# A change to a kernel

A Trainium2 kernel in raw Bass. Each change is traced through the code before it is run; then its result is given, and at the end why.

## The inputs

From the reference program:

~~~python
D_MODEL = 1024
BATCH = 1
SEQ = 256
DEPTH = 2
RET_HEADS = 4
RET_DK = 128
RET_DV = 128
FOX_HEADS = 8
FOX_DH = 64
D_FF = 2816
CHUNK = 128
Q_BLOCK = 128
ROPE_BASE = 10000.0
EPS = 1e-6
RET_QK = RET_HEADS * RET_DK
RET_V = RET_HEADS * RET_DV
FOX_W = FOX_HEADS * FOX_DH
IN_SPLITS = (RET_QK, RET_QK, RET_V, RET_V, FOX_W, FOX_W, FOX_W, FOX_HEADS, D_MODEL, D_MODEL)
IN_COLS = sum(IN_SPLITS)
GRID_W = 64
CTX_LEN = 256
HEAD_DIM = 64
A_Q_HEADS = 16
A_KV_HEADS = 4
A_GROUP = A_Q_HEADS // A_KV_HEADS
WINDOW = 128
BLOCK = 128
B_HEADS = D_MODEL // (2 * HEAD_DIM)
N_EXPERTS = 16
N_GROUPS = 4
GROUP_SIZE = N_EXPERTS // N_GROUPS
TOP_K = 2
GROUP_SCORE_K = 2
D_EXPERT = D_MODEL // 2
ROPE_THETA = 10000.0
N_A_LAYERS = (DEPTH + 1) // 2
N_B_LAYERS = DEPTH // 2
DEEPNORM_ALPHA = (2 * DEPTH) ** 0.25
DEEPNORM_BETA = (8 * DEPTH) ** -0.25
LN_EPS = 1e-6
SUBLN_EPS = 1e-5
NEG_INF = -1e30
ATTN_SCALE = HEAD_DIM ** -0.5
F32 = jnp.float32
_drawn_inputs = setup_inputs
def setup_inputs(seed=0):
    out = dict(first_inputs(seed))
    for name, value in second_inputs(seed + 1).items():
        if name != "x":
            out[name + "_2"] = value
    return out
def setup_inputs(seed=0):
    import zlib
    import numpy as np
    out = dict(_drawn_inputs(seed))
    spreads = {}
    factors = {'norm_ffn1': 3.225,
     'ret_norm': 16.758,
     'norm_ffn2': 3.668,
     'b_ada_2': 3.131,
     'sink_a_2': 56.348,
     'lambda_b_2': 6.026,
     'subln_b_2': 124.097,
     'b_forget': 3.361,
     'norm_final': 3.169}
    for name, (base, spread) in spreads.items():
        noise = np.random.default_rng([zlib.crc32(name.encode()), seed]).standard_normal(out[name].shape)
        drawn = base * np.exp(spread * noise) if base else spread * noise
        out[name] = __import__('jax').numpy.asarray(drawn.astype(out[name].dtype))
    for name, factor in factors.items():
        out[name] = (out[name] * factor).astype(out[name].dtype)
    return out
~~~

## The kernel

This version passes the check below. Parts that the changes do not touch are left out, as marked.

~~~python
from contextlib import ExitStack
import numpy as np
import concourse.bass as bass
from concourse import mybir
P = 128
D = 1024
FF = 2816
NE = 16
DE = 512
ALU = mybir.AluOpType
ACT = mybir.ActivationFunctionType
F32 = mybir.dt.float32
# ... lines 13 to 57 left out
class Count:
    def __init__(self, handle, known):
        self.handle, self.known, self.n, self.seen = handle, known, 0, {}
    def up(self, event=None, by=1):
        self.n += by
        if event is not None:
            self.also(event)
        return self.handle, by
    def also(self, event):
        assert event not in self.seen, event
        self.seen[event] = self.n
    def at(self, event):
        return self.handle, (1 if self.known is None else self.known[event])
# ... lines 71 to 75 left out
    def wait_ge(self, handle, value):
        if self.met.get(id(handle), 0) < value:
            self.met[id(handle)] = value
            self.e.wait_ge(handle, value)
class Banks:
    def __init__(self, ids):
        self.ids, self.i = ids, 0
    def take(self):
        self.i += 1
        return self.ids[(self.i - 1) % len(self.ids)]
NRAW = 4
SUB = 1024
NSPLIT = 5
# ... lines 89 to 91 left out
OFF = {"rq": 0, "rk": 512, "rv": 1024, "rg": 1536, "fq": 2048, "fk": 2560, "fv": 3072, "ff": 3584,
# ... lines 93 to 95 left out
def build(nc, A, out, consts, decay, known):
    with ExitStack() as ctx:
# ... lines 98 to 104 left out
        HI = sb("HI", [P, NSPLIT, SUB], F32R)
        LO = sb("LO", [P, NSPLIT, SUB], F32R)
        FR = sb("FR", [P, 8192], F32R)
# ... lines 108 to 119 left out
        PS = [ctx.enter_context(nc.psum_tensor(f"PS{i}", [P, 512], F32)) for i in range(8)]
# ... lines 121 to 124 left out
        hi_done, lo_done = count("weight_hi_done"), count("weight_lo_done")
# ... lines 126 to 137 left out
        C, at = {}, 0
# ... lines 139 to 157 left out
        XTh = FR[:, 0:2048].rearrange("p (k t) -> p k t", k=8)
        XTl = FR[:, 2048:4096].rearrange("p (k t) -> p k t", k=8)
        X4h = FR[:, 0:4096].rearrange("p (k t) -> p k t", k=8)
        X4l = FR[:, 4096:8192].rearrange("p (k t) -> p k t", k=8)
        rs = [stat[:, t:t + 1] for t in range(2)]
# ... lines 163 to 172 left out
        def tile(x, t):
            return x[:, :, t * P:(t + 1) * P]
        def half_of(t, v):
            return t[:, 512 * v:512 * v + 512]
        bank = {}
        freed = [[] for _ in range(8)]
        chunks, parts, of = [], [], {}
# ... lines 180 to 182 left out
        def plan(name, w, k0, nk, c0, ncol, gain, whole=False):
            n, ks, mine = len(chunks), max(1, SUB // ncol), []
            chunks.append((w, k0, nk, c0, ncol, gain))
            for k in range(0, nk, ks):
                mine.append(len(parts))
                if whole:
                    whole_parts.add(len(parts))
                else:
                    splits.append(len(parts))
                parts.append((n, k, min(ks, nk - k)))
            span.append((mine[0], mine[-1]))
            of.setdefault(name, []).extend(mine)
            return mine
        def chunk_ap(n):
            w, k0, nk, c0, ncol, _ = chunks[n]
# ... lines 198 to 203 left out
        def turn_of(m):
            lo, hi = 0, len(splits)
            while lo < hi:
                mid = (lo + hi) // 2
                lo, hi = (mid + 1, hi) if splits[mid] < m else (lo, mid)
            return lo
        def halves_at(m):
            n, _, nk = parts[m]
            i = turn_of(m) % NSPLIT
            return (X[:, i, 0:nk * chunks[n][4]].rearrange("p (k c) -> p k c", k=nk) for X in (HI, LO))
# ... lines 214 to 224 left out
        def chunk_cuts(m):
            n, k, nk = parts[m]
            w, k0, _, _, ncol, gain = chunks[n]
# ... lines 228 to 236 left out
        def hi_parts(e, q, m, most=NSPLIT):
            for _ in range(min(most, until(m) - split_hi[0])):
                i = split_hi[0]
                j = splits[i]
                split_hi[0] += 1
                n = parts[j][0]
                q.wait_ge(raw_in[n % NRAW].handle, 16 * (n // NRAW + 1))
                if i >= NSPLIT:
                    q.wait_ge(*pe.at(f"used {splits[i - NSPLIT]}"))
                for c, g in chunk_cuts(j):
                    e.activation(HI[:, i % NSPLIT, c], raw_of(j)[:, c], ACT.Copy,
                                 scale=1.0 if g is None else g).then_inc(*hi_done.up())
                hi_done.also(j)
        def lo_parts(e, q, m, most=NSPLIT):
            for _ in range(min(most, until_low(m) - split_lo[0])):
                i = split_lo[0]
                j = splits[i]
                split_lo[0] += 1
                q.wait_ge(*hi_done.at(j))
                for c, g in chunk_cuts(j):
                    hi = HI[:, i % NSPLIT, c].bitcast(F32)
                    if g is None:
                        e.tensor_tensor(LO[:, i % NSPLIT, c], raw_of(j)[:, c], hi, ALU.subtract).then_inc(*lo_done.up())
                    else:
                        e.scalar_tensor_tensor(LO[:, i % NSPLIT, c], raw_of(j)[:, c], g, hi, ALU.mult,
                                               ALU.subtract).then_inc(*lo_done.up())
                lo_done.also(j)
        def load_chunks(e, q, m, end=None):
            while sent[0] < len(chunks):
                n = sent[0]
                if n == end:
                    return
                if any(b <= first_part(n) and b > m for b in edge):
                    return
                if n >= NRAW:
                    j = last_part(n - NRAW)
                    if j in whole_parts:
                        if j >= m:
                            return
                        q.wait_ge(*pe.at(f"used {j}"))
                    else:
                        if turn_of(j) >= until_low(m):
                            return
                        q.wait_ge(*lo_done.at(j))
                sent[0] += 1
                _, _, nk, _, ncol, _ = chunks[n]
                raw = RAW[:, n % NRAW, 0:nk * ncol].rearrange("p (k c) -> p k c", k=nk)
                e.dma_start(raw, chunk_ap(n)).then_inc(*raw_in[n % NRAW].up(by=16))
# ... lines 285 to 288 left out
        def pe_bank(q, name, rot):
            b = bank[name] = rot.take()
            return b
        def pe_free(q, b):
            for c, event in freed[b]:
                q.wait_ge(*c.at(event))
        def pe_gemm(e, q, name, w, k0, nk, c0, ncol, xh, xl, tiles, banks, first, last, gain=None):
            for m in plan(name, w, k0, nk, c0, ncol, gain):
                _, k, kk = parts[m]
                hi, lo = halves_at(m)
                q.wait_ge(*lo_done.at(m))
                for i, t in enumerate(tiles):
# ... lines 301 to 304 left out
                    for j in range(kk):
                        h, ll = tile(xh, t)[:, k + j, :], tile(xl, t)[:, k + j, :]
# ... lines 307 to 315 left out
        def pe_proj(e, q, name, w, c0, ncol, xh, xl, tiles, banks, gain=None):
            if ncol > 256:
                pe_gemm(e, q, name, w, 0, 4, c0, ncol, xh[:, 0:4, :], xl[:, 0:4, :], tiles, banks, True, False, gain)
                pe_gemm(e, q, name, w, 4, 4, c0, ncol, xh[:, 4:8, :], xl[:, 4:8, :], tiles, banks, False, True, gain)
            else:
                pe_gemm(e, q, name, w, 0, 8, c0, ncol, xh, xl, tiles, banks, True, True, gain)
        def pe_by_tile(e, q, name, w, c0, xh, xl, tiles, banks, ready, gain=None):
            mine = of.get(name) or [m for k0 in (0, 4) for m in plan(name, w, k0, 4, c0, 512, gain)]
            for i, t in enumerate(tiles):
                ready(t)
                pe_free(q, banks[i])
                for m in mine:
                    n, k, kk = parts[m]
                    hi, lo = halves_at(m)
                    if i == 0:
                        q.wait_ge(*lo_done.at(m))
                    for j in range(kk):
                        r = chunks[n][1] + k + j
                        h, ll, o = tile(xh, t)[:, r, :], tile(xl, t)[:, r, :], PS[banks[i]][:, :]
# ... lines 335 to 357 left out
        def every(src, n, at=0):
# ... lines 359 to 362 left out
        def act_hi(e, q, name, dst, m=4):
            q.wait_ge(*pe.at(name))
            e.activation(dst, turned(name, m), ACT.Copy).then_inc(*act.up(f"{name} hi"))
        def dve_lo(e, q, name, dst, hi, m=4):
            q.wait_ge(*act.at(f"{name} hi"))
            e.tensor_tensor(dst, turned(name, m), hi.bitcast(F32), ALU.subtract).then_inc(*dve.up(f"{name} lo"))
# ... lines 369 to 400 left out
        def act_start(e, q):
            q.wait_ge(*pe.at("gains turned"))
            e.activation(gcol, PS[0][:, 0:48], ACT.Copy).then_inc(*act.up("gains"))
# ... lines 404 to 417 left out
        def act_norm(e, q, s):
# ... lines 419 to 428 left out
            for t in range(2):
# ... lines 430 to 432 left out
                e.activation(HB[:, t, :], XL[:, t, :], ACT.Square, accum_out=rs[t]).then_inc(*act.up(f"{s} sq {t}"))
# ... lines 434 to 438 left out
        def dve_norm(e, q, s):
# ... lines 440 to 448 left out
            for t in range(2):
                q.wait_ge(*act.at(f"{s} sq {t}"))
                e.tensor_scalar(rs[t], rs[t], 1.0 / D, EPS, ALU.mult, ALU.add).then_inc(*dve.up(f"{s} ms {t}"))
        def pool_norm(e, q, s):
            for t in range(2):
                q.wait_ge(*dve.at(f"{s} ms {t}"))
                e.tensor_tensor(rs[t], rs[t], C["half"].to_broadcast([P, 1]), ALU.pow).then_inc(
# ... lines 456 to 463 left out
        def pe_ffn(e, q, f):
# ... lines 465 to 469 left out
            for j in range(7):
# ... lines 471 to 476 left out
                if j < 6:
                    c0, ncol = BLOCKS[j]
                    ba = [pe_bank(q, f"{s} a {j} {t}", rot) for t in range(2)]
                    if j == 0:
                        pe_by_tile(e, q, f"{s} a 0", w_in, c0, XTh, XTl, [0, 1], ba,
                                   lambda t: q.wait_ge(*dve.at(f"{s} xT {t}1 lo")), gain)
# ... lines 483 to 486 left out
                    bb = [pe_bank(q, f"{s} b {j} {t}", rot) for t in range(2)]
# ... lines 488 to 496 left out
        def pe_ffn_out(e, q, s, w_out, j):
# ... lines 498 to 504 left out
            for k0 in range(0, pc // P, 2):
                for m in plan(f"{s} out {j}", w_out, c0 // P + k0, 2, 0, D, None):
                    k = k0 + parts[m][1]
                    hi, lo = halves_at(m)
                    q.wait_ge(*lo_done.at(m))
                    first = j == 0 and k == 0
                    for t in range(2):
                        a, b = tile(gh, t)[:, k, :], tile(gl, t)[:, k, :]
                        for h in range(2):
# ... lines 514 to 516 left out
                            hh, ll = half_of(hi[:, 0, :], h), half_of(lo[:, 0, :], h)
# ... lines 518 to 520 left out
                    x.then_inc(*pe.up(f"used {m}"))
            pe.also(f"{s} out {j}")
        def pe_ffn_end(e, q, s, w_out, c0, gh, gl):
            mine = plan(f"{s} out 5", w_out, c0 // P, 2, 0, D, None)
            for t in range(2):
                for m in mine:
                    hi, lo = halves_at(m)
                    q.wait_ge(*lo_done.at(m))
                    a, b = tile(gh, t)[:, parts[m][1], :], tile(gl, t)[:, parts[m][1], :]
                    for h in range(2):
                        o, hh, ll = PS[4 + 2 * t + h][:, :], half_of(hi[:, 0, :], h), half_of(lo[:, 0, :], h)
# ... lines 532 to 540 left out
        def act_ffn(e, q, f):
            s = f"ffn{f}"
            act_norm(e, q, s)
            for j in range(7):
# ... lines 545 to 550 left out
                if j < 6:
# ... lines 552 to 554 left out
                    for t in range(2):
                        q.wait_ge(*pe.at(f"{s} a {j} {t}"))
                        q.wait_ge(*pool.at(f"{s} rs {t}"))
                        if j > 1:
                            q.wait_ge(*dve.at(f"{s} g {j - 2}1"))
                        e.activation(ffn_s[j % 2][:, t, 0:ncol], PS[bank[f"{s} a {j} {t}"]][:, 0:ncol], ACT.Silu,
                                     scale=rs[t]).then_inc(*act.up(f"{s} silu {j}{t}"))
# ... lines 562 to 625 left out
        def act_cond(e, q):
            q.wait_ge(*const_in.at("all"))
            q.wait_ge(*pe.at("c turned"))
            e.activation(ccol, PS[0][:, 0:16], ACT.Copy).then_inc(*act.up("c"))
            e.activation(csig, PS[0][:, 0:16], ACT.Exp, scale=-1.0).then_inc(*act.up("c exp"))
            for i, n in enumerate(("ident", "cmask", "wmask")):
                e.activation(MK[:, P * i:P * i + P], C[n], ACT.Copy).then_inc(*act.up("masks" if i == 2 else None))
# ... lines 633 to 643 left out
        def pe_ada(e, q, s, groups):
            for l, g in groups:
                b = 5
                for k in range(8):
                    for m in plan(f"ada {l}{g}{k}", ("w_ada_2", l), k, 1, 2048 * g, 2048, None, whole=True):
# ... lines 649 to 656 left out
                        x.then_inc(*pe.up(f"used {m}"))
# ... lines 658 to 660 left out
        def act_ada(e, q, s, groups, stage, stage_free):
            for i, (l, g) in enumerate(groups):
# ... lines 663 to 680 left out
                mod_out[v].also(f"mod {l}{g}")
        def dve_ada(e, q, s, groups, stage):
            for l, g in groups:
                v = side[l, g]
                for k in range(8):
                    if s not in SPLIT_FROM:
                        lo_parts(e, q, of[f"ada {l}{g}{k}"][0])
                    yield
# ... lines 689 to 691 left out
        def sp_ada(e, q, s, groups):
            for l, g in groups:
                for k in range(8):
                    for m in of[f"ada {l}{g}{k}"]:
                        load_chunks(e, q, m)
        M_FILL = [[(0, 0), (0, 1)], [(0, 2), (1, 1)]]
# ... lines 698 to 703 stand in the diff
         m_ct0, m_ct1) = carve(*[1024] * 7, 512, 512, 512, 512, 512, 512, 512, 256, 256, 2048, 64, 128, 128)
        m_tok, m_p, m_pt, m_ct, m_ab = [m_tok0, m_tok1], [m_p0, m_p1, m_p2], [m_pt0, m_pt1], [m_ct0, m_ct1], [m_a, m_b]
        lfB = m_lfB.rearrange("p (t h c) -> p t h c", t=2, h=8)
        lfM = GB[:, 0, :].rearrange("p (h c) -> p h c", h=8)
        tri_ones = CN[:, 129:385]
        m_nm, m_ss = stat[:, 64:80], stat[:, 80:96]
        m_e = [p[:, 256 * v:256 * v + 256] for p in m_p for v in range(2)]
# ... lines 711 to 713 left out
        FT = [FR[:, 6144 + 1024 * i:7168 + 1024 * i].rearrange("p (k t) -> p k t", k=4) for i in range(2)]
        MIX_DST = {"rq": m_q, "rk": m_k, "fq": m_fq, "fk": m_fk}
        m_stage = [HB[:, t, 0:512] for t in range(2)]
        def pe_mix(e, q, l):
            s, w, gain = f"mix{l}", ("w_in", l), 2 + l
# ... lines 719 to 724 stand in the diff
                    pe_by_tile(e, q, f"{s} rq", w, OFF[name], XTh, XTl, [0, 1], bb,
                               lambda t: q.wait_ge(*dve.at(f"{s} xT {t}1 lo")), gain)
                else:
                    pe_proj(e, q, f"{s} {name}", w, OFF[name], ncol, XTh, XTl, [0, 1], bb, gain)
                for t in range(2):
                    freed[bb[t]] = [(dve, f"{s} {name} out {t}")] if name in ("rq", "rk") else \
                        [(act, f"{s} {name} out {t}")]
            def narrow():
                m, = plan(f"{s} ff", w, 0, 8, OFF["ff"], 8, gain)
                hi, lo = halves_at(m)
                q.wait_ge(*lo_done.at(m))
                pe_free(q, 4)
                o = PS[4][0:8, 0:256]
                for k in range(8):
                    e.matmul(o, hi[:, k, :], XTh[:, k, :], start=k == 0, stop=False)
                    e.matmul(o, lo[:, k, :], XTh[:, k, :], start=False, stop=False)
                    x = e.matmul(o, hi[:, k, :], XTl[:, k, :], start=False, stop=k == 7)
                x.then_inc(*pe.up(f"{s} ff"))
                pe.also(f"used {m}")
            def turn_narrow():
                q.wait_ge(*act.at(f"{s} ff rows"))
# ... lines 746 to 748 left out
                x.then_inc(*pe.up(f"{s} ff turned"))
                freed[4] = [(dve, f"{s} ff out 1")]
            def turn(name):
                for t in range(2):
                    if name in ("rq", "rk"):
# ... lines 754 to 758 left out
            project("rq")
            project("rk")
            turn("rq")
            project("rv")
            turn("rk")
            project("fv")
            narrow()
            project("fq")
            turn_narrow()
            project("fk")
# ... lines 769 to 775 stand in the diff
                q.wait_ge(*act.at(f"{s} rv out {t}"))
            for h in range(5):
                if h < 4:
                    b = pe_bank(q, f"{s} ret {h}", rot)
                    pe_free(q, b)
                    qq, kk = m_q[:, 256 * h:256 * h + 256], m_k[:, 256 * h:256 * h + 256]
                    e.matmul(PS[b][:, 0:256], kk[:, 0:P], qq, start=True, stop=True)
                    e.matmul(PS[b][:, 256:384], kk[:, P:256], qq[:, P:256], start=True, stop=True).then_inc(
                        *pe.up(f"{s} ret {h}"))
                    freed[b] = [(dve, f"{s} decayed {h}")]
                if h:
                    g, p = h - 1, m_p[(h - 1) % 3]
                    v0, v1 = (half_of(m_v, t)[:, P * g:P * g + P] for t in range(2))
                    if g == 0:
                        pe_free(q, 6)
                        pe_free(q, 7)
# ... lines 792 to 802 left out
            for t in range(2):
                q.wait_ge(*act.at(f"{s} fv out {t}"))
# ... lines 805 to 809 left out
            for i in range(11):
                pair = (2 * i, 2 * i + 1)
                if i < 8:
# ... lines 813 to 815 left out
                    for u in pair:
# ... lines 817 to 819 left out
                        kk = m_fk[o:o + 64, 256 * (h // 2):256 * (h // 2) + 256]
# ... lines 821 to 831 left out
                for _ in range(fills(i)):
                    next(fill, None)
                if 0 <= i - 1 < 8:
                    b, n = rot.take(), 1 + (i - 1) // 4
                    pe_free(q, b)
                    bank[f"{s} pT {i - 1}"] = b
                    for v, u in enumerate((2 * i - 2, 2 * i - 1)):
                        q.wait_ge(*act.at(f"{s} exp {u}"))
                        for k in range(n):
                            x = e.matmul(PS[b][:, (n * v + k) * P:(n * v + k + 1) * P], m_e[u % 6][:, k * P:k * P + P], ident,
# ... lines 842 to 847 stand in the diff
                        if h == 0:
                            pe_free(q, 6 + t)
                        q.wait_ge(*copies(i - 2).at(f"{s} pT in {i - 2}"))
                        for j in range(1 + t):
                            at = P * ((1 + t) * (u % 2) + j)
# ... lines 853 to 857 left out
                if i == 2:
                    turn_out("rT", m_tok[0], dve.at(f"{s} gated 0"), 0)
                if i == 3:
                    turn_out("rT", m_tok[1], dve.at(f"{s} gated 1"), 1)
                if i == 7:
# ... lines 863 to 874 stand in the diff
                    for t in range(2):
                        q.wait_ge(*dve.at(f"{s} {name} {t} lo"))
                    pe_gemm(e, q, f"{s} {wo}{h}", (wo, l), 0, 4, 512 * h, 512, xh, xl, [0, 1], yb, True, True)
                    for t in range(2):
                        freed[yb[t]] = [(dve, f"{s} {go}{h} gated {t}")]
            pe.also(f"{s} branches")
            for t in range(2):
                for g in range(2):
                    q.wait_ge(*dve.at(f"{s} merged {g}{t}"))
                    b = pe_turn(e, q, f"{s} mT {t}{g}", blocks(HB[:, t, :], 4, 4 * g), rot)
                    freed[b] = [(dve, f"{s} mT {t}{g} lo")]
            for h in range(2):
                bb = [pe_bank(q, f"{s} y{h} {t}", rot) for t in range(2)]
                pe_by_tile(e, q, f"{s} y{h}", ("w_out", l), 512 * h, XTh, XTl, [0, 1], bb,
                           lambda t: q.wait_ge(*dve.at(f"{s} mT {t}1 lo")))
                for t in range(2):
                    freed[bb[t]] = [(dve, f"{s} x {t}{h}")]
            pe.also(f"{s} done")
        def act_mix(e, q, l):
# ... lines 894 to 896 left out
            def parts_of(name):
                for m in of[f"{s} {name}"]:
                    hi_parts(e, q, m)
            def turn_in(name):
                for t in range(2):
                    q.wait_ge(*pe.at(f"{s} {name}T {t}"))
                    e.activation(MIX_DST[name].rearrange("p (h c) -> p h c", h=4)[:, :, t * P:t * P + P],
                                 turned(f"{s} {name}T {t}"), ACT.Copy).then_inc(*act.up(f"{s} {name}T {t} in"))
            def keep(name, dst, func, scale):
                for t in range(2):
                    q.wait_ge(*pe.at(f"{s} {name} {t}"))
                    q.wait_ge(*pool.at(f"{s} rs {t}"))
# ... lines 909 to 913 left out
                    e.activation(dst(t), PS[bank[f"{s} {name} {t}"]][:, :], func, scale=scale(t)).then_inc(
                        *act.up(f"{s} {name} out {t}"))
            parts_of("rq")
            parts_of("rk")
            turn_in("rq")
            parts_of("rv")
            turn_in("rk")
            keep("rv", lambda t: half_of(m_v, t), ACT.Copy, lambda t: rs[t])
            parts_of("fv")
            keep("fv", lambda t: half_of(m_fv, t), ACT.Copy, lambda t: rs[t])
            parts_of("ff")
            q.wait_ge(*pe.at(f"{s} ff"))
            e.activation(m_ff, PS[4][0:8, 0:256], ACT.Copy).then_inc(*act.up(f"{s} ff rows"))
            parts_of("fq")
            keep("fq", lambda t: m_tok[t], ACT.Copy, lambda t: stat[:, 2 + t:3 + t])
# ... lines 929 to 935 stand in the diff
                e1 = m_lf[:, 24 * t + 8:24 * t + 16]
                q.wait_ge(*dve.at(f"{s} ff neg {t}"))
                e.activation(e1, e1, ACT.Exp).then_inc(*act.up(f"{s} ff exp {t}"))
            for t in range(2):
                e1, e2 = m_lf[:, 24 * t + 8:24 * t + 16], m_lf[:, 24 * t + 16:24 * t + 24]
# ... lines 941 to 946 stand in the diff
                q.wait_ge(*pe.at(f"{s} fkT {t}"))
                e.activation(m_tok[t], PS[6 + t][:, :], ACT.Copy).then_inc(*act.up(f"{s} ret kept {t}"))
            def turn_hi(name, dst, t):
                act_hi(e, q, f"{s} {name} {t}", tile(dst, t))
            for i in range(11):
                for _ in range(fills(i)):
                    next(fill, None)
                if i >= SPLIT_FROM[s]:
                    hi_parts(e, q, of["ada %d%d7" % M_FILL[l][-1]][0], 1)
                if i < 8:
                    for u in (2 * i, 2 * i + 1):
                        w = P * (1 + u // 8)
                        q.wait_ge(*dve.at(f"{s} nm {u}"))
                        q.wait_ge(*pe.at(f"{s} pT {u // 2 - 3}" if u > 5 else f"{s} ret out 3"))
                        e.activation(m_e[u % 6][:, 0:w], PS[bank[f"{s} qk {u}"]][:, 0:w], ACT.Exp, bias=m_nm[:, u:u + 1],
                                     accum_out=m_ss[:, u:u + 1]).then_inc(*act.up(f"{s} exp {u}"))
                if 0 <= i - 1 < 8 and copies(i - 1) is act:
                    w = 2 * P * (1 + (i - 1) // 4)
                    q.wait_ge(*pe.at(f"{s} pT {i - 1}"))
                    if i > 1:
                        q.wait_ge(*pe.at(f"{s} pv {2 * i - 3}"))
                    e.activation(m_ps[:, 0:w], PS[bank[f"{s} pT {i - 1}"]][:, 0:w], ACT.Copy).then_inc(
# ... lines 969 to 974 stand in the diff
                    turn_hi("rT", RT[0], 1)
                if i == 7:
                    turn_hi("fT", FT[0], 0)
            for _ in fill:
# ... lines 979 to 993 stand in the diff
            q.wait_ge(*pe.at(f"{s} branches"))
            for t in range(2):
                for g in range(2):
                    act_hi(e, q, f"{s} mT {t}{g}", tile(XTh, t)[:, 4 * g:4 * g + 4, :])
            for h in range(2):
                parts_of(f"y{h}")
        def dve_mix(e, q, l):
# ... lines 1001 to 1003 left out
            def parts_of(name):
                for m in of[f"{s} {name}"]:
                    lo_parts(e, q, m)
            for t in range(2):
                q.wait_ge(*pool.at(f"{s} rs {t}"))
                e.tensor_scalar(m_ct[t][:, 0:64], C["cos1"][:, 64 * t:64 * t + 64], rs[t], None, ALU.mult).then_inc(
                    *dve.up())
                e.tensor_scalar(m_ct[t][:, 64:128], C["sin1"][:, 64 * t:64 * t + 64], rs[t], None, ALU.mult).then_inc(
# ... lines 1012 to 1031 left out
            parts_of("rv")
            parts_of("fv")
            parts_of("ff")
            for t in range(2):
                e.tensor_scalar(stat[:, 2 + t:3 + t], rs[t], 0.125, None, ALU.mult).then_inc(*dve.up(f"{s} rq8 {t}"))
            parts_of("fq")
            q.wait_ge(*pe.at(f"{s} ff turned"))
            for t in range(2):
                z, e1, e2 = (m_lf[:, 24 * t + 8 * i:24 * t + 8 * i + 8] for i in range(3))
                e.scalar_tensor_tensor(z, PS[4][:, 16 * t:16 * t + 8], rs[t], bfor[l], ALU.mult, ALU.add).then_inc(
                    *dve.up(f"{s} ff out {t}"))
                q.wait_ge(*dve.last())
                e.tensor_scalar(e1, z, -1.0, None, ALU.mult).then_inc(*dve.up())
# ... lines 1045 to 1051 stand in the diff
                e.tensor_scalar(e1, e1, 1.0, None, ALU.add).then_inc(*dve.up(f"{s} ff one {t}"))
                e.tensor_scalar(z, z, 0.0, None, ALU.min).then_inc(*dve.up(f"{s} ff min {t}"))
            def decay_spread(t):
                z, _, e2 = (m_lf[:, 24 * t + 8 * i:24 * t + 8 * i + 8] for i in range(3))
                q.wait_ge(*dve.at(f"{s} ff min {t}"))
                q.wait_ge(*act.at(f"{s} ff ln {t}"))
# ... lines 1058 to 1063 left out
            for h in range(5):
                if h < 4:
                    p, b = m_p[h % 3], bank[f"{s} ret {h}"]
                    q.wait_ge(*pe.at(f"{s} ret {h}"))
                    if h == 3:
                        q.wait_ge(*pe.at(f"{s} ret out 0"))
                    e.tensor_tensor(p[:, 0:256], PS[b][:, 0:256], dec[:, h, :, :].rearrange("p b c -> p (b c)"),
                                    ALU.mult).then_inc(*dve.up())
                    e.tensor_tensor(p[:, 256:384], PS[b][:, 256:384], dec[:, h, 0, :], ALU.mult).then_inc(
                        *dve.up(f"{s} decayed {h}"))
                if h == 0:
                    decay_one(0)
# ... lines 1076 to 1081 stand in the diff
                sq = HB[:, t, 512:1024]
                q.wait_ge(*act.at(f"{s} ret kept {t}"))
                q.wait_ge(*act.at(f"{s} sq {t}"))
                e.tensor_tensor(sq, m_tok[t], m_tok[t], ALU.mult).then_inc(*dve.up())
                q.wait_ge(*dve.last())
                e.reduce_sum(ss, heads(sq, 4), AX).then_inc(*dve.up(f"{s} ret sq {t}"))
                q.wait_ge(*dve.last())
                e.tensor_scalar(ss, ss, 1.0 / 128, EPS, ALU.mult, ALU.add).then_inc(*dve.up(f"{s} ret ms {t}"))
            def ret_gate(t):
                ss = stat[:, 16 + 4 * t:20 + 4 * t]
                q.wait_ge(*pool.at(f"{s} ret rs {t}"))
# ... lines 1093 to 1095 left out
                q.wait_ge(*pool.at(f"{s} gain {t}"))
                e.tensor_tensor(m_tok[t], m_tok[t], half_of(m_g, t), ALU.mult).then_inc(*dve.up(f"{s} gated {t}"))
            def fox_out(t):
# ... lines 1099 to 1102 left out
                q.wait_ge(*pool.at(f"{s} rk rope 1"))
                e.tensor_tensor(heads(m_ab[t], 8), heads(PS[6 + t][:, :], 8), r.unsqueeze(2).to_broadcast([P, 8, 64]),
                                ALU.mult).then_inc(*dve.up(f"{s} fox {t}"))
            for i in range(11):
# ... lines 1107 to 1132 left out
                if i == 3:
                    dve_lo(e, q, f"{s} rT 1", tile(RT[1], 1), tile(RT[0], 1))
                if i == 7:
                    dve_lo(e, q, f"{s} fT 0", tile(FT[1], 0), tile(FT[0], 0))
            for _ in fill:
# ... lines 1138 to 1144 stand in the diff
                    for t in range(2):
                        m, y = half_of(HB[:, t, :], h), PS[bank[f"{s} {wo}{h} {t}"]][:, :]
                        q.wait_ge(*pe.at(f"{s} {wo}{h} {t}"))
                        q.wait_ge(*act.at(f"{s} {go}{h} sig {t}"))
                        if go == "gr":
                            if h == 0:
# ... lines 1151 to 1157 stand in the diff
                            e.tensor_tensor(m, m, m_ab[t], ALU.add).then_inc(*dve.up(f"{s} merged {h}{t}"))
            for t in range(2):
                for g in range(2):
                    dve_lo(e, q, f"{s} mT {t}{g}", tile(XTl, t)[:, 4 * g:4 * g + 4, :],
                           tile(XTh, t)[:, 4 * g:4 * g + 4, :])
            for h in range(2):
                lo_parts(e, q, of[f"{s} y{h}"][0])
                for t in range(2):
                    if t:
                        parts_of(f"y{h}")
# ... lines 1168 to 1171 left out
        def pool_mix(e, q, l):
# ... lines 1173 to 1176 left out
            for name in ("rq", "rk"):
                for t in range(2):
                    o4 = m_tok[t].rearrange("p (h a d) -> p h a d", h=4, a=2)
                    q.wait_ge(*dve.at(f"{s} {name} out {t}"))
                    if name == "rk":
# ... lines 1182 to 1185 left out
            for t in range(2):
                ss = stat[:, 16 + 4 * t:20 + 4 * t]
                q.wait_ge(*dve.at(f"{s} ret ms {t}"))
                e.tensor_tensor(ss, ss, C["half"].to_broadcast([P, 4]), ALU.pow).then_inc(*pool.up(f"{s} ret rs {t}"))
                q.wait_ge(*act.at(f"{s} rg out {t}"))
                e.tensor_tensor(half_of(m_g, t), half_of(m_g, t), rnorm[l], ALU.mult).then_inc(
# ... lines 1192 to 1205 stand in the diff
        def sp_gain(e, q, name, row, slot):
            e.dma_start(GB[:, slot, :], spread_rows(row)).then_inc(*gain_in[slot].up(name, by=16))
        def act_row(e, q, landed, event, l, which, sec, dst):
            q.wait_ge(*mod_out[side[l, sec // 2]].at(f"mod {l}{sec // 2}"))
            e.dma_start(dst, spread_rows(MOD[l, which:which + 1, 1024 * sec:1024 * sec + 1024])).then_inc(
# ... lines 1211 to 1223 left out
        def act_last_norm(e, q):
            for t in range(2):
# ... lines 1226 to 1228 left out
                e.activation(HB[:, t, :], XL[:, t, :], ACT.Square, accum_out=rs[t]).then_inc(*act.up(f"last sq {t}"))
        def dve_hid_gain(e, q):
            q.wait_ge(*gain_in[0].at("g_final"))
            q.wait_ge(*hid_in[0].at("hid rows 0"))
            e.scalar_tensor_tensor(h_sc[0], h_sc[0], 1.0, GB[:, 0, :], ALU.add, ALU.mult).then_inc(*dve.up("hid gain"))
        def dve_last_norm(e, q):
            for t in range(2):
                q.wait_ge(*act.at(f"last sq {t}"))
                e.tensor_scalar(rs[t], rs[t], 1.0 / D, EPS, ALU.mult, ALU.add).then_inc(*dve.up(f"last ms {t}"))
            q.wait_ge(*dve.at("hid gain"))
            for t in range(2):
                q.wait_ge(*pool.at(f"last rs {t}"))
                e.scalar_tensor_tensor(HB[:, t, :], XL[:, t, :], rs[t], h_sc[0], ALU.mult, ALU.mult).then_inc(*dve.up())
                q.wait_ge(*dve.last())
                e.tensor_tensor(HB[:, t, :], HB[:, t, :], h_sh[0], ALU.add).then_inc(*dve.up(f"qa hid {t}"))
        def dve_last_x(e, q):
            for t in range(2):
                e.scalar_tensor_tensor(XL[:, t, :], XL[:, t, :], rs[t], GB[:, 0, :], ALU.mult, ALU.mult).then_inc(
# ... lines 1247 to 1259 left out
        def pool_last_norm(e, q):
            for t in range(2):
                q.wait_ge(*dve.at(f"last ms {t}"))
                e.tensor_tensor(rs[t], rs[t], C["half"].to_broadcast([P, 1]), ALU.pow).then_inc(
# ... lines 1264 to 1323 left out
        def dve_add_half(e, q, s, g, h, u, src, gate):
            xs = half_of(stream(g), h)
            e.tensor_tensor(u, src, half_of(gate, h), ALU.mult).then_inc(*dve.up(f"{s} gated {g}{h}"))
# ... lines 1327 to 1339 left out
        def dve_norms(e, q, s, gain, tiles):
            for g in tiles:
                x = stream(g)
                q.wait_ge(*pool.at(f"{s} rstd {g}"))
                q.wait_ge(*(end_in.at("gains") if gain == "m1" else gain_in[1].at(f"g {gain}")))
                e.scalar_tensor_tensor(x, x, mv(g, 0), GB[:, 1, :], ALU.subtract, ALU.mult).then_inc(*dve.up())
                if gain != "m1":
                    q.wait_ge(*gain_in[0].at(f"b {gain}"))
# ... lines 1348 to 1386 left out
        def pe_attn_a(e, q):
# ... lines 1388 to 1401 left out
            for blk in A_BLOCKS:
                bb = [pe_bank(q, f"{s} p{blk} {t}", rot) for t in range(4)]
# ... lines 1404 to 1418 left out
            for i in range(n + 5):
                if i == 16:
                    rot3 = Banks([0, 1, 2, 3, 4])
                if i < n:
# ... lines 1423 to 1426 left out
                    for v, u in enumerate(pair):
                        qq, kk = a_q4[64 * v:64 * v + 64, m, t * P:t * P + P], a_k4[64 * v:64 * v + 64, m // 2, :]
# ... lines 1429 to 1431 left out
                        else:
                            e.matmul(B[:, 0:256], qq, kk[:, 256:512], start=True, stop=True).then_inc(
# ... lines 1434 to 1474 left out
        def act_attn_a(e, q):
# ... lines 1476 to 1478 left out
            def turn_in(blk):
                for t in range(4):
                    dst = a_k4 if blk == 2 else a_q4[:, 4 * blk:4 * blk + 4, :]
                    q.wait_ge(*pe.at(f"{s} tT {blk}{t}"))
                    e.activation(dst[:, :, t * P:t * P + P], turned(f"{s} tT {blk}{t}"),
                                 ACT.Copy, scale=1.0 if blk == 2 else 0.125).then_inc(*act.up(f"{s} tT in {blk}{t}"))
            last = None
            for blk in A_BLOCKS:
# ... lines 1487 to 1490 left out
                for t in range(4):
                    src = PS[bank[f"{s} p{blk} {t}"]][:, :]
                    q.wait_ge(*pe.at(f"{s} p{blk} {t}"))
                    if t >= 2:
                        if last is not None:
                            q.wait_ge(*pe.at(f"{s} tT {last}{t}"))
                        if blk == 2:
                            e.activation(doubled(a_tok[t]), twice(src[:, 0:256]), ACT.Copy).then_inc(
                                *act.up(f"{s} tok {blk}{t}"))
                        else:
                            e.activation(a_tok[t], src, ACT.Copy).then_inc(*act.up(f"{s} tok {blk}{t}"))
                    if blk == 2:
                        if t < 2:
                            q.wait_ge(*dve.at(f"{s} rope {blk}{t}"))
                        e.activation(a_v[:, 256 * t:256 * t + 256], src[:, 256:512], ACT.Copy).then_inc(
# ... lines 1506 to 1513 left out
            for i in range(n + 5):
# ... lines 1515 to 1532 left out
                if 0 <= u < 2 * n and a_norms(u) is act:
                    q.wait_ge(*dve.at(f"{s} den {u // 2}"))
                    e.activation(a_p[u % 8], a_p[u % 8], ACT.Copy, scale=a_ss[:, u:u + 1]).then_inc(
                        *act.up(f"{s} normed {u}"))
                j = i - 3
                if 0 <= j < n and (j < 16 or a_copies(j) is act):
                    q.wait_ge(*pe.at(f"{s} pT {2 * j}"))
                    q.wait_ge(*pe.at(f"{s} pv {j - 2}" if j > 1 else f"{s} p1 3"))
                    e.activation(a_pt[j % 2][0], PS[bank[f"{s} pT {2 * j}"]][:, :], ACT.Copy).then_inc(
# ... lines 1542 to 1630 left out
        def pe_attn_out(e, q, l):
# ... lines 1632 to 1638 left out
            for h in range(2):
                bb = [pe_bank(q, f"{s} p{h} {t}", rot) for t in tiles]
# ... lines 1641 to 1657 left out
        def dve_attn_out(e, q, l):
# ... lines 1659 to 1665 left out
            last, early = tiles[-1], tiles[:-2]
# ... lines 1667 to 1814 left out
        def further(e, q, l, mine, one, first=None, end=None, i=0, last=None, count=None, to=None):
# ... lines 1816 to 1840 left out
        def pe_add_late(e, q, l, n, t, h, start, last):
# ... lines 1842 to 1844 left out
            else:
                q.wait_ge(*dve.at(f"m{l} gated {LATE[n]}{h}"))
# ... lines 1847 to 1849 left out
        def pe_further(e, q, l, count):
# ... lines 1851 to 1872 left out
            def more(i, last):
                q.wait_ge(*more_dve.at(f"m{l} more {i} gated"))
# ... lines 1875 to 1908 left out
            def one(i, s, prev):
                q.wait_ge(*more_xg.at(f"{s} x"))
                if prev and l == 0:
                    q.wait_ge(*more_dve.at(f"{prev} gated"))
# ... lines 1913 to 1977 left out
        def act_further(e, q, l):
# ... lines 1979 to 1986 left out
            def one(i, s, prev):
                if prev and l == 0:
                    q.wait_ge(*more_dve.at(f"{prev} gated"))
# ... lines 1990 to 1996 left out
                for h in range(2):
                    e.activation(half_of(x_y[0], h), PS[h][:, :], ACT.Copy).then_inc(*more_act.up())
# ... lines 1999 to 2006 left out
        def dve_hot_more(e, q, l, i, c):
            s, wide = f"m{l} more {i}", X_WIDE[l]
            row, mine = by_result(x_gs[:, 0:8]), x_mw.rearrange("p (k t) -> p k t", k=2)
            q.wait_ge(*c.last())
            e.tensor_scalar(mine, by_result(x_gsel[:, 0:8]), x_lcol[:, i:i + 1], None, ALU.is_equal).then_inc(*c.up())
            q.wait_ge(*c.last())
            e.tensor_tensor(mine, mine, by_result(x_s2[:, 12:20]), ALU.mult).then_inc(*c.up())
            q.wait_ge(*c.last())
            slot = C["iota"][:, P - wide:P].unsqueeze(1).to_broadcast([P, P // wide, wide])
            for t in range(2):
                hot, tmp = (x.rearrange("p (a c) -> p a c", c=wide) for x in (x_hot_more[:, P * t:P * t + P], x_hot_tmp))
                e.tensor_scalar(hot, slot, row[:, 0, t:t + 1], mine[:, 0, t:t + 1], ALU.is_equal, ALU.mult).then_inc(*c.up())
# ... lines 2019 to 2041 left out
                def up(event):
                    made[0] += 1
                    return more_dve.handle, 1
# ... lines 2045 to 2146 left out
        def pe_down(e, q, name, w, xh, xl, banks, between=None):
            for k0 in (0, 2):
                if k0 and between:
                    between()
                for m in plan(name, w, k0, 2, 0, D, None):
                    k = k0 + parts[m][1]
                    hi, lo = halves_at(m)
                    q.wait_ge(*lo_done.at(m))
                    for h in range(2):
                        if k == 0:
                            pe_free(q, banks[h])
                        o, hh, ll = PS[banks[h]][:, :], half_of(hi[:, 0, :], h), half_of(lo[:, 0, :], h)
# ... lines 2159 to 2169 left out
        def pe_moe(e, q, l, rot):
            s, NT = f"m{l}", X_TILES[l]
            m, = plan(f"{s} router", ("w_router_2",), 0, 8, 0, 16, None)
            hi, lo = halves_at(m)
            def logits(t0, t1):
# ... lines 2175 to 2178 left out
                for k in range(8):
                    h, ll = X4h[:, k, t0 * P:t1 * P], X4l[:, k, t0 * P:t1 * P]
# ... lines 2181 to 2468 left out
        def dve_route(e, q, l):
            s, NT = f"m{l}", X_TILES[l]
            N16 = 16 * NT
            sg, bb, ing, _, wgt, slot, t0, t1, t2 = (z[:, 0:N16] for z in x_z)
# ... lines 2473 to 2552 left out
        def dve_late_weights(e, q, l):
# ... lines 2554 to 2562 left out
            col, slot, ww, early = (by_result(x) for x in (x_gsel[:, 0:8], x_s2[:, 4:12], x_s2[:, 12:20], x_ew))
# ... lines 2564 to 2781 left out
        def pe_attn_b(e, q):
# ... lines 2783 to 2789 left out
            for blk in range(6):
# ... lines 2791 to 2797 left out
                bb = [pe_bank(q, f"{s} p{blk} {t}", rot) for t in tiles]
# ... lines 2799 to 3056 left out
        def _(e):
# ... lines 3058 to 3069 left out
        def _(e):
# ... lines 3071 to 3084 left out
        def _(e):
# ... lines 3086 to 3099 left out
        def _(e):
# ... lines 3101 to 3113 left out
        def _(e):
# ... lines 3115 to 3133 left out
def kernel(**inputs):
# ... lines 3135 to 3144 left out
    _, known = program(None)
    nc, _ = program(known)
    r = _run(nc, [arrays], core_ids=[0])
    return r.results[0]["out_0"]
~~~

## The check

Each version is built for the chip and then run in the instruction-level simulator with its race detector on. The run must end, and the outputs must be finite and agree with the reference within bounds. A version can fail by a data race, a semaphore race, a deadlock, NaN or inf, wrong values, a read of memory that it has not written, or a refusal by the build. The simulator fills memory that was never written with NaN and refuses most reads of bytes that still belong to an earlier tile.

## Change 1, to the kernel above

~~~diff
--- before.py
+++ after.py
@@ -698,6 +698,7 @@
         SPLIT_FROM = {"mix0": 7, "mix1": 7, "qa": 30, "qb": 0}
         def fills(i):
             return 2 if i < 2 else 1
+        EARLY = (2, 2, 2, 2, 0, 0, 0, 0, 0, 4, 4)
         def copies(i):
             return dve if i % 2 else act
         (m_q, m_k, m_v, m_g, m_fq, m_fk, m_fv, m_tok0, m_tok1, m_a, m_b, m_p0, m_p1, m_p2, m_pt0, m_pt1, m_lfB, m_lf,
@@ -719,6 +720,28 @@
             rot = Banks([0, 1, 2, 3, 6, 7])
             fill = pe_ada(e, q, s, M_FILL[l])
             pe_norm(e, q, s, rot)
+            def early_gate(mine):
+                for t in range(2):
+                    bank[f"{s} gr0 {t}"] = 4
+                    pe_free(q, 4)
+                    for m in mine:
+                        n, k, kk = parts[m]
+                        hi, lo = halves_at(m)
+                        q.wait_ge(*lo_done.at(m))
+                        for j in range(kk):
+                            r = chunks[n][1] + k + j
+                            h, ll, o = tile(XTh, t)[:, r, :], tile(XTl, t)[:, r, :], PS[4][:, :]
+                            e.matmul(o, h, hi[:, j, :], start=r == 0, stop=False)
+                            e.matmul(o, h, lo[:, j, :], start=False, stop=False)
+                            x = e.matmul(o, ll, hi[:, j, :], start=False, stop=r == 7)
+                            if r == 7:
+                                x.then_inc(*pe.up(f"{s} gr0 {t}"))
+                            elif t and j == kk - 1:
+                                x.then_inc(*pe.up())
+                            if t and j == kk - 1:
+                                pe.also(f"used {m}")
+                            yield
+                    freed[4] = [(act, f"{s} gr0 kept {t}")]
             def project(name, ncol=512):
                 bb = [pe_bank(q, f"{s} {name} {t}", rot) for t in range(2)]
                 if name == "rq":
@@ -769,7 +792,8 @@
             turn("fq")
             project("rg")
             turn("fk")
-            rot = Banks([4, 0, 1, 2, 3])
+            rot = Banks([0, 1, 2, 3])
+            early = early_gate([m for k0 in (0, 4) for m in plan(f"{s} gr0", w, k0, 4, OFF["gr"], 512, gain)])
             for t in range(2):
                 for name in ("rqT", "rkT"):
                     q.wait_ge(*act.at(f"{s} {name} {t} in"))
@@ -842,6 +866,8 @@
                                          start=True, stop=True, is_transpose=True)
                     x.then_inc(*pe.up(f"{s} pT {i - 1}"))
                     freed[b] = [(copies(i - 1), f"{s} pT in {i - 1}")]
+                for _ in range(EARLY[i]):
+                    next(early)
                 if 0 <= i - 2 < 8:
                     for u in (2 * i - 4, 2 * i - 3):
                         t, h = u // 8, u % 8
@@ -863,12 +889,15 @@
                     turn_out("fT", m_ab[0], dve.at(f"{s} fox 0"), 0)
             for _ in fill:
                 pass
+            for _ in early:
+                pass
             for h in range(2):
                 for wo, go, (xh, xl), name in (("w_o_ret", "gr", RT, "rT"), ("w_o_fox", "gf", FT, "fT")):
-                    bb = [pe_bank(q, f"{s} {go}{h} {t}", rot) for t in range(2)]
-                    pe_proj(e, q, f"{s} {go}{h}", w, OFF[go] + 512 * h, 512, XTh, XTl, [0, 1], bb, gain)
-                    for t in range(2):
-                        freed[bb[t]] = [(act, f"{s} {go}{h} sig {t}")]
+                    if h or go == "gf":
+                        bb = [pe_bank(q, f"{s} {go}{h} {t}", rot) for t in range(2)]
+                        pe_proj(e, q, f"{s} {go}{h}", w, OFF[go] + 512 * h, 512, XTh, XTl, [0, 1], bb, gain)
+                        for t in range(2):
+                            freed[bb[t]] = [(act, f"{s} {go}{h} sig {t}")]
                     if h == 0 and go == "gf":
                         turn_out("fT", m_ab[1], dve.at(f"{s} fox 1"), 1)
                     yb = [pe_bank(q, f"{s} {wo}{h} {t}", rot) for t in range(2)]
@@ -929,7 +958,8 @@
             parts_of("fk")
             turn_in("fq")
             keep("fk", lambda t: m_tok[t], ACT.Copy, lambda t: rs[t])
-            parts_of("rg")
+            hi_parts(e, q, of[f"{s} rg"][0])
+            hi_parts(e, q, of[f"{s} rg"][0])
             keep("rg", lambda t: half_of(m_g, t), ACT.Silu, lambda t: rs[t])
             turn_in("fk")
             for t in range(2):
@@ -941,6 +971,7 @@
                 q.wait_ge(*dve.at(f"{s} ff one {t}"))
                 e.activation(e2, e1, ACT.Ln).then_inc(*act.up(f"{s} ff ln {t}"))
             for h in range(5):
+                hi_parts(e, q, of[f"{s} gr0"][0], 1)
                 next(fill, None)
             def ret_keep(t):
                 q.wait_ge(*pe.at(f"{s} ret out 3"))
@@ -969,6 +1000,12 @@
                         *act.up(f"{s} pT in {i - 1}"))
                 if i < 2:
                     ret_keep(i)
+                if i in (4, 10):
+                    t = 0 if i == 4 else 1
+                    q.wait_ge(*pe.at(f"{s} gr0 {t}"))
+                    q.wait_ge(*pe.at(f"{s} ret 3"))
+                    e.activation(half_of(m_q, t), PS[4][:, :], ACT.Copy, scale=rs[t]).then_inc(
+                        *act.up(f"{s} gr0 kept {t}"))
                 if i == 2:
                     turn_hi("rT", RT[0], 0)
                 if i == 3:
@@ -979,15 +1016,21 @@
                 pass
             for h in range(2):
                 for wo, go in (("w_o_ret", "gr"), ("w_o_fox", "gf")):
-                    parts_of(f"{go}{h}")
+                    if h or go == "gf":
+                        parts_of(f"{go}{h}")
                     if h == 0 and go == "gf":
                         turn_hi("fT", FT[0], 1)
                     for t in range(2):
+                        if h == 0 and go == "gr":
+                            q.wait_ge(*act.at(f"{s} gr0 kept {t}"))
+                            e.activation(half_of(m_q, t), half_of(m_q, t), ACT.Sigmoid).then_inc(
+                                *act.up(f"{s} gr0 sig {t}"))
+                            continue
                         q.wait_ge(*pe.at(f"{s} {go}{h} {t}"))
-                        if go == "gr":
-                            q.wait_ge(*(dve.at(f"{s} gr0 gated {t}") if h else pe.at(f"{s} pT 7")))
+                        if go == "gf":
+                            q.wait_ge(*(dve.at(f"{s} merged 0{t}") if h else dve.at(f"{s} fT {t} lo")))
                         else:
-                            q.wait_ge(*(dve.at(f"{s} merged 0{t}") if h else dve.at(f"{s} fT {t} lo")))
+                            q.wait_ge(*pe.at(f"{s} pT 7"))
                         e.activation((m_p if go == "gr" else m_ab)[t], PS[bank[f"{s} {go}{h} {t}"]][:, :], ACT.Sigmoid,
                                      scale=rs[t]).then_inc(*act.up(f"{s} {go}{h} sig {t}"))
                     parts_of(f"{wo}{h}")
@@ -1045,7 +1088,8 @@
                 q.wait_ge(*dve.last())
                 e.tensor_tensor(e1, e1, z, ALU.min).then_inc(*dve.up(f"{s} ff neg {t}"))
             parts_of("fk")
-            parts_of("rg")
+            lo_parts(e, q, of[f"{s} rg"][0])
+            lo_parts(e, q, of[f"{s} rg"][0])
             def decay_one(t):
                 z, e1 = (m_lf[:, 24 * t + 8 * i:24 * t + 8 * i + 8] for i in range(2))
                 q.wait_ge(*act.at(f"{s} ff exp {t}"))
@@ -1076,6 +1120,7 @@
                     decay_one(1)
                 if h in (1, 2):
                     decay_spread(h - 1)
+                lo_parts(e, q, of[f"{s} gr0"][0], 1)
                 next(fill, None)
             def ret_norm(t):
                 ss = stat[:, 16 + 4 * t:20 + 4 * t]
@@ -1138,7 +1183,8 @@
                 pass
             for h in range(2):
                 for wo, go in (("w_o_ret", "gr"), ("w_o_fox", "gf")):
-                    parts_of(f"{go}{h}")
+                    if h or go == "gf":
+                        parts_of(f"{go}{h}")
                     if h == 0 and go == "gf":
                         dve_lo(e, q, f"{s} fT 1", tile(FT[1], 1), tile(FT[0], 1))
                     parts_of(f"{wo}{h}")
@@ -1151,7 +1197,8 @@
                                 for group in M_FILL[l]:
                                     q.wait_ge(*mod_out[side[group]].at("mod %d%d" % group))
                             q.wait_ge(*dve.at(f"{s} ret sq {t}"))
-                            e.tensor_tensor(m, m_p[t], y, ALU.mult).then_inc(*dve.up(f"{s} gr{h} gated {t}"))
+                            e.tensor_tensor(m, m_p[t] if h else half_of(m_q, t), y, ALU.mult).then_inc(
+                                *dve.up(f"{s} gr{h} gated {t}"))
                         else:
                             e.tensor_tensor(m_ab[t], m_ab[t], y, ALU.mult).then_inc(*dve.up(f"{s} gf{h} gated {t}"))
                             q.wait_ge(*dve.last())
@@ -1192,14 +1239,15 @@
                     *pool.up(f"{s} gain {t}"))
         def sp_mix(e, q, l):
             s = f"mix{l}"
-            for name in ("rq", "rk", "rv", "fv", "ff", "fq", "fk", "rg"):
+            for name in ("rq", "rk", "rv", "fv", "ff", "fq", "fk", "rg", "gr0"):
                 for m in of[f"{s} {name}"]:
                     load_chunks(e, q, m)
             sp_ada(e, q, s, M_FILL[l])
             for h in range(2):
                 for name in ("gr", "w_o_ret", "gf", "w_o_fox"):
-                    for m in of[f"{s} {name}{h}"]:
-                        load_chunks(e, q, m)
+                    if h or name != "gr":
+                        for m in of[f"{s} {name}{h}"]:
+                            load_chunks(e, q, m)
             for h in range(2):
                 for m in of[f"{s} y{h}"]:
                     load_chunks(e, q, m)
~~~

### Trace

1. Hunks in order.
- `EARLY`: 11 counts, one per fox trip.
- `early_gate`: a TensorE generator; bank 4, XTh/XTl, split slots, events `gr0 0/1` and `used m`.
- `rot` shrinks from [4,0,1,2,3] to [0,1,2,3]; the gr0 plan moves ahead of the ada plans.
- The fox loop steps the generator; the branch loop skips gr0's projection.
- ACT: rg splitting is reduced; gr0 splitting goes into the ret loop; `gr0 kept` at i=4 and 10 writes m_q; the sigmoid runs in place; the gr1 wait changes.
- DVE: matching lo_parts, and the gated multiply reads m_q for h=0.
- SP: gr0 is loaded after rg.

2. Does the generator run its full length on the right trips? gr0 has two chunks of 4 x 512. With SUB=1024, ks=2, so there are 4 parts of 2 rows and 8 yields per tile, 16 in all. EARLY sums to 2·4+4+4 = 16. Trips 0..3 make yields 1..8, so r=7 of t=0 is issued at i=3. Trip 9 resumes, sets `freed[4]` to `gr0 kept 0`, takes bank 4 again and makes rows 0..3; trip 10 makes rows 4..7. `for _ in early: pass` only runs the tail that sets `freed[4]` to `gr0 kept 1`. No `next` meets StopIteration.

3. Is the sum right? `start=r == 0` opens the group, `stop=r == 7` closes it, and each row gives h·hi, h·lo and ll·hi. The group stays open over trips 0..3, and the Trainium skill ties first_mm clearing to one bank and its quadrants, so matmuls in other banks do not disturb it. rot no longer contains 4, and pe_ada uses b=5. The gain goes through `plan(..., gain)` as before. Values hold.

4. Does anyone touch bank 4 unordered? The first `pe_free(q, 4)` meets `freed[4] = [(dve, f"{s} ff out 1")]`, after DVE's reads of PS[4]. ACT's earlier read, `ff rows`, was awaited in turn_narrow. ACT reads at i=4 after `gr0 0`; PE starts t=1 after `gr0 kept 0`. ACT at i=10 waits on `gr0 1`. Both directions have semaphores.

5. Is m_q free to be overwritten? It has 1024 columns, so half_of gives 0:512 and 512:1024. Its printed readers are the ret matmuls with `m_q[:, 256*h:...]`, h up to 3; the copy waits on `ret 3`, whose increment is on the last such matmul, and matmuls complete in order. That event also follows `rqT in`, so the earlier ACT writes are covered. The fox queries use m_fq.

6. Is the sigmoid correct? Copy with scale rs[t], then Sigmoid in place, equals sigmoid(rs·y). The wait on `gr0 kept t` orders the same-engine read after write. DVE still waits on `{go}{h} sig {t}`, which exists as `gr0 sig`, then reads half_of(m_q, t). Names and bytes agree.

7. The removed wait: gr1 waited on `gr0 gated` because both used m_p. Now gr0 does not touch m_p; gr1 is m_p's first writer after the softmax, and it waits on `pT 7`, the last PE read of m_e (m_p's halves). gf keeps its two waits with the condition inverted.

8. Does `used` mark slots too soon? `pe.also(f"used {m}")` only runs with t=1, on an incremented matmul, after t=0's reads. gr0 therefore holds four of five slots until trips 9 and 10. Part 0 and 1 are released in trip 9, 2 and 3 in trip 10.

9. Can that holding deadlock? ACT from i=7 splits one part per trip if the hidden `until` allows it: w_o_ret0[0] reuses rg[3]'s slot; at i=8 w_o_ret0[1] waits on `used` of gr0[0], made in PE trip 9. Does PE reach trip 9's EARLY without ACT trip 8? PE trip 8 needs exp 14, 15 and `pT in 6`, both in ACT trip 7. EARLY precedes the pv block, so DVE's `pT in 7` in its trip 8 is not needed first. ACT at i=9 needs gr0[1] (PE 9), at i=10 gr0[2] (PE 10, before any need of ACT 10). The raw chunk for w_o_ret0 reuses ada chunk 12 of 0..15; if PE makes one fill per ret trip (its line is hidden), it is used by about trip 5. No cycle.

10. Do the splits arrive in the ret loop? ACT enters that loop after `ff ln 1`, which needs DVE's `ff one 1`. DVE's new lo_parts sits at the end of trip h=0; could it wait on a hi that ACT has not reached? `decay_one(1)` is line 1076, directly under `decay_one(0)` in the h == 0 block and at the same indentation, so both finish before the lo_parts. ACT's loop then makes up to five parts without waiting on DVE's loop, except through fills. Four are enough for gr0.

11. Could a fifth call run ahead to w_o_ret0, whose raw chunk loads after the ada chunks? That depends on the hidden `until` and `until_low`. In the kernel before the change `parts_of("rg")` stood in front of the ada chunks with later gr0 splits behind them, so a bound of plain turn plus five would already have stalled there. The printed lines point to a bound on chunks; the exact expression is unseen.

12. SP order: PE plans rg, gr0, then ada lazily on the first `next(fill)`; no printed fill precedes the plan. Ada chunks 2 and 3 reuse gr0's raw slots and wait on lo_done of gr0[1] and gr0[3]. DVE makes these by h=3 at the latest, needing only `ret 3` and `ret out 0`; under the same reading, PE's fills for those chunks come no earlier than h=2 and h=3.

13. Four rotating banks in the branch loop: w_o_ret0 takes two, gf0 two, fT 1 the bank freed by `gr0 gated`, w_o_fox0 one of those and one freed by `gf0 sig`. DVE gates gr0 before parts_of gf0, with sig made ahead of ACT's parts_of. ACT makes turn_hi fT 1 before gf0 sig, and fT 1 needs only DVE. No loop. In the fox loop each bank's qk release comes from exp of a trip ACT can finish.

14. Weighing: every new read has a named producer and a wait. The riskiest new access is ACT's write of m_q with PS[4] reuse, closed by the waits on `ret 3`, `gr0 {t}` and `gr0 kept 0`. What remains is a hang through the unseen split bounds. The forecast is a pass.

Verdict before the run: it passes the check (chance of passing: 81 in 100).

### Result

The version passed the check. It also gave the right result on a Trainium2 chip.

## Why change 1 passed

A near version deadlocked:

~~~text
DeadlockException: Deadlock detected!
simulate(): machine quiescent with 58 timeline(s) still parked — deadlock:
  core 0 I-13552: parked on SemWait { wait: SyncWait { sync_type: semaphore, id: 109, ant_name: Some("weight_landed3"), wait_mode: sem_ge_imm, wait_value: Some(224), wait_reg: None }, receive_overhead_ns: 8 }
  core 0 I-1558: parked on SemWait { wait: SyncWait { sync_type: semaphore, id: 102, ant_name: Some("dve_done"), wait_mode: sem_ge_imm, wait_value: Some(76), wait_reg: None }, receive_overhead_ns: 29 }
[cut]
~~~

From that version to this one:

~~~diff
--- before.py
+++ after.py
@@ -721,6 +721,5 @@
             fill = pe_ada(e, q, s, M_FILL[l])
             pe_norm(e, q, s, rot)
-            def pe_early_gate():
-                mine = [m for k0 in (0, 4) for m in plan(f"{s} gr0", w, k0, 4, OFF["gr"], 512, gain)]
+            def early_gate(mine):
                 for t in range(2):
                     bank[f"{s} gr0 {t}"] = 4
@@ -795,5 +794,5 @@
             turn("fk")
             rot = Banks([0, 1, 2, 3])
-            early = pe_early_gate()
+            early = early_gate([m for k0 in (0, 4) for m in plan(f"{s} gr0", w, k0, 4, OFF["gr"], 512, gain)])
             for t in range(2):
                 for name in ("rqT", "rkT"):
~~~

The easiest place to break was the order of chunks. `plan` appends to `chunks`, and `load_chunks` sends them in that order through NRAW = 4 raw slots. ACT and DVE split gr0 already in the ret loop, by `hi_parts(e, q, of[f"{s} gr0"][0], 1)` and its `lo_parts` twin, and `hi_parts` waits for the raw chunk to land.

The line that keeps it right is `early = early_gate([m for k0 in (0, 4) for m in plan(...)])`: the list argument is built at the call, before any printed `next(fill, None)` on TensorE. That a generator body runs only from its first `next` is Python's rule.

In the near version `plan` stood inside the generator. Its first `next(early)` comes in fox trip 0, after `fills(0)` = 2 ada fills and any in left-out lines of the ret loop. The gr0 chunks then lay behind ada chunks, whose slots `load_chunks` frees only at `pe.at(f"used {j}")`. Likely ACT waited in the ret loop for gr0, its load waited for TensorE's ada work, and TensorE waited for DVE, whose `lo_parts` waits on ACT's `hi_done`.

The message fits: `weight_landed3` at 224 is 16·14, which as `raw_in[3]` means chunk 55, and the `dve_done` wait fits an engine held up behind DVE. It does not name the waiting engines or close the cycle.

The trace in hindsight. The forecast was right. Step 12 decided it: "PE plans rg, gr0, then ada lazily" is the order that the near version lost, though step 14 ranked the m_q write as riskiest instead.

Step 12 is false in "needing only `ret 3` and `ret out 0`": the printed `lo_parts` also waits on `hi_done.at(j)`, and the DVE loop waits on `ff exp` and `ff ln` from ACT.

The result settles the doubts of steps 9 to 12, which rested on left-out lines: `until`, `until_low` and the fills of TensorE's ret loop. No hang arose.

To carry over. When a projection is moved ahead of streamed weights and issued from a Python generator, check when its `plan` call really runs: chunk order must follow the order in which the engines need the chunks, the split ones and the whole ones alike.
